# A change to a kernel

A Trainium2 kernel in Tile for eight cores. Each change is traced through the code before it is run; then its result is given, and at the end why.

## The reference

~~~python
import jax, jax.numpy as jnp
from jax import lax
import numpy as np
D_MODEL = 1024
BATCH = 1
SEQ = 1024
DEPTH = 1
N_HEADS = 8
HEAD_DIM = 64
ATTN_WIDTH = N_HEADS * HEAD_DIM
IDX_HEADS = 8
IDX_DIM = 64
TOPK_MAX = 256
Q_BLOCK = 128
CONV_CH = 512
CONV_WIDTH = 31
D_FF = -(-8 * D_MODEL // (3 * 256)) * 256
N_MOD = 6
EPS = 1e-6
kernel_name = "hybrid_dsa_conformer_gated_block"
def _in_split_sizes():
    return [ATTN_WIDTH, ATTN_WIDTH, ATTN_WIDTH,
            IDX_HEADS * IDX_DIM, IDX_DIM, IDX_HEADS,
            2 * CONV_CH, D_MODEL, D_MODEL]
def rmsnorm(x, g):
    xf = x.astype(jnp.float32)
    y = xf * lax.rsqrt(jnp.mean(xf * xf, axis=-1, keepdims=True) + EPS) * g.astype(jnp.float32)
    return y.astype(x.dtype)
def layernorm(x, g, b):
    xf = x.astype(jnp.float32)
    mu = jnp.mean(xf, axis=-1, keepdims=True)
    var = jnp.mean(jnp.square(xf - mu), axis=-1, keepdims=True)
    y = (xf - mu) * lax.rsqrt(var + EPS) * g.astype(jnp.float32) + b.astype(jnp.float32)
    return y.astype(x.dtype)
def modulate(h, shift, scale):
    return h * (1.0 + scale[:, None, :]) + shift[:, None, :]
def dsa_attention(q, k, v, q_idx, k_idx, w_idx):
    B, S = q.shape[0], q.shape[1]
    topk = min(TOPK_MAX, S // 4)
    n_blocks = S // Q_BLOCK
    f32 = jnp.float32
    slopes = jnp.exp2(-8.0 * jnp.arange(1, N_HEADS + 1, dtype=f32) / N_HEADS)
    key_pos = jnp.arange(S)
    k_idx32 = k_idx.astype(f32)
    gather = jax.vmap(lambda arr, ix: arr[ix])
    def one_block(i):
        start = i * Q_BLOCK
        qb = lax.dynamic_slice_in_dim(q, start, Q_BLOCK, axis=1).astype(f32)
        qib = lax.dynamic_slice_in_dim(q_idx, start, Q_BLOCK, axis=1).astype(f32)
        wb = lax.dynamic_slice_in_dim(w_idx, start, Q_BLOCK, axis=1).astype(f32)
        q_pos = start + jnp.arange(Q_BLOCK)
        idx_logits = jnp.einsum('btjd,bsd->btjs', qib, k_idx32) * (IDX_DIM ** -0.5)
        score = jnp.einsum('btj,btjs->bts', wb, jax.nn.relu(idx_logits))
        causal = key_pos[None, :] <= q_pos[:, None]
        score = jnp.where(causal[None], score, -jnp.inf)
        _, sel = lax.top_k(score, topk)
        k_sel = gather(k, sel).astype(f32)
        v_sel = gather(v, sel).astype(f32)
        s = jnp.einsum('bthd,btkhd->bhtk', qb, k_sel) * (HEAD_DIM ** -0.5)
        dist = (q_pos[None, :, None] - sel).astype(f32)
        s = s - slopes[None, :, None, None] * dist[:, None]
        valid = sel <= q_pos[None, :, None]
        s = jnp.where(valid[:, None], s, -jnp.inf)
        p = jax.nn.softmax(s, axis=-1)
        out = jnp.einsum('bhtk,btkhd->bthd', p, v_sel)
        return out.astype(q.dtype)
    outs = lax.map(one_block, jnp.arange(n_blocks))
    return jnp.transpose(outs, (1, 0, 2, 3, 4)).reshape(B, S, N_HEADS * HEAD_DIM)
def conformer_conv(u, w_dw, b_dw, ln_g, ln_b):
    a, g = jnp.split(u, 2, axis=-1)
    z = a * jax.nn.sigmoid(g)
    z = lax.conv_general_dilated(z, w_dw, window_strides=(1,), padding=[(CONV_WIDTH - 1, 0)],
                                 dimension_numbers=('NWC', 'WIO', 'NWC'),
                                 feature_group_count=CONV_CH) + b_dw
    z = layernorm(z, ln_g, ln_b)
    return jax.nn.silu(z)
def setup_float32(seed: int = 0) -> dict:
    key = jax.random.key(0)
    ks = jax.random.split(key, 20)
    n_in = sum(_in_split_sizes())
    def nrm(k, shape, fan_in, gain=1.0):
        return jax.random.normal(k, shape, jnp.float32) * (gain * fan_in ** -0.5)
    def gain_vec(k, shape):
        return 1.0 + 0.02 * jax.random.normal(k, shape, jnp.float32)
    def small(k, shape):
        return 0.02 * jax.random.normal(k, shape, jnp.float32)
    return {
        "x": jax.random.normal(ks[0], (BATCH, SEQ, D_MODEL), jnp.float32),
        "c": jax.random.normal(ks[1], (BATCH, D_MODEL), jnp.float32),
        "norm_mix_g": gain_vec(ks[2], (DEPTH, D_MODEL)),
        "w_in": nrm(ks[3], (DEPTH, D_MODEL, n_in), D_MODEL),
        "w_dw": nrm(ks[4], (DEPTH, CONV_WIDTH, 1, CONV_CH), CONV_WIDTH),
        "b_dw": small(ks[5], (DEPTH, CONV_CH)),
        "conv_ln_g": gain_vec(ks[6], (DEPTH, CONV_CH)),
        "conv_ln_b": small(ks[7], (DEPTH, CONV_CH)),
        "w_attn_proj": nrm(ks[8], (DEPTH, ATTN_WIDTH, D_MODEL), ATTN_WIDTH),
        "w_conv_proj": nrm(ks[9], (DEPTH, CONV_CH, D_MODEL), CONV_CH),
        "w_out": nrm(ks[10], (DEPTH, D_MODEL, D_MODEL), D_MODEL),
        "norm_ffn_g": gain_vec(ks[11], (DEPTH, D_MODEL)),
        "w_ffn_in": nrm(ks[12], (DEPTH, D_MODEL, 2 * D_FF), D_MODEL),
        "w_ffn_out": nrm(ks[13], (DEPTH, D_FF, D_MODEL), D_FF),
        "w_ada": nrm(ks[14], (DEPTH, D_MODEL, N_MOD * D_MODEL), D_MODEL, 0.5),
        "b_ada": small(ks[15], (DEPTH, N_MOD * D_MODEL)),
        "norm_final_g": gain_vec(ks[16], (D_MODEL,)),
    }
def reference_float32(x, c, norm_mix_g, w_in, w_dw, b_dw, conv_ln_g, conv_ln_b, w_attn_proj,
              w_conv_proj, w_out, norm_ffn_g, w_ffn_in, w_ffn_out, w_ada, b_ada, norm_final_g):
    B, S, _ = x.shape
    split_at = list(np.cumsum(_in_split_sizes())[:-1])
    c_act = jax.nn.silu(c)
    for l in range(DEPTH):
        mod = c_act @ w_ada[l] + b_ada[l]
        sh_m, sc_m, g_m, sh_f, sc_f, g_f = jnp.split(mod, N_MOD, axis=-1)
        h = modulate(rmsnorm(x, norm_mix_g[l]), sh_m, sc_m)
        proj = h @ w_in[l]
        q, k, v, qi, ki, wi, u, ga, gb = jnp.split(proj, split_at, axis=-1)
        q = q.reshape(B, S, N_HEADS, HEAD_DIM)
        k = k.reshape(B, S, N_HEADS, HEAD_DIM)
        v = v.reshape(B, S, N_HEADS, HEAD_DIM)
        qi = qi.reshape(B, S, IDX_HEADS, IDX_DIM)
        wi = wi * (IDX_HEADS ** -0.5)
        y_attn = dsa_attention(q, k, v, qi, ki, wi) @ w_attn_proj[l]
        y_conv = conformer_conv(u, w_dw[l], b_dw[l], conv_ln_g[l], conv_ln_b[l]) @ w_conv_proj[l]
        merged = jax.nn.sigmoid(ga) * y_attn + jax.nn.sigmoid(gb) * y_conv
        x = x + g_m[:, None, :] * (merged @ w_out[l])
        h = modulate(rmsnorm(x, norm_ffn_g[l]), sh_f, sc_f)
        a, b = jnp.split(h @ w_ffn_in[l], 2, axis=-1)
        x = x + g_f[:, None, :] * ((jax.nn.silu(a) * b) @ w_ffn_out[l])
    return rmsnorm(x, norm_final_g)
_drawn_inputs = setup_float32
def setup_float32(seed=0):
    import zlib
    import numpy as np
    out = dict(_drawn_inputs(seed))
    spreads = {}
    factors = {'norm_mix_g': 5.052,
     'b_dw': 8.0,
     'conv_ln_g': 24.801,
     'conv_ln_b': 25.67,
     'norm_ffn_g': 8.0,
     'norm_final_g': 8.029}
    for name, (base, spread) in spreads.items():
        noise = np.random.default_rng([zlib.crc32(name.encode()), seed]).standard_normal(out[name].shape)
        drawn = base * np.exp(spread * noise) if base else spread * noise
        out[name] = __import__('jax').numpy.asarray(drawn.astype(out[name].dtype))
    for name, factor in factors.items():
        out[name] = (out[name] * factor).astype(out[name].dtype)
    return out
def setup_inputs():
    return {k: jnp.asarray(v).astype(jnp.bfloat16) for k, v in setup_float32(0).items()}
def reference(**inputs):
    out = reference_float32(**{k: v.astype(jnp.float32) for k, v in inputs.items()})
    return jax.tree.map(lambda v: v.astype(jnp.bfloat16), out)
~~~

## The kernel

This version passes the check below. Lines that stand in the diff are not repeated here, as marked.

~~~python
from concourse import mybir
import concourse.bass as bass
from concourse.masks import make_identity
F32 = mybir.dt.float32
BF = mybir.dt.bfloat16
F16 = mybir.dt.float16
A = mybir.AluOpType
AF = mybir.ActivationFunctionType
AX = mybir.AxisListType
GROUPS = [list(range(8))]
CORES = ("core_a", "core_b", "hbm")
D = 1024
DFF = 2816
# ... lines 14 to 20 stand in the diff
    nc = tc.nc
    out = outs[0]
    pid = nc.partition_id()
    x = ins["x"][0]
    w_in = ins["w_in"][0].rearrange("(j p) n -> p j n", p=128)
    w_fi = ins["w_ffn_in"][0].rearrange("(j p) n -> p j n", p=128)
    w_fo = ins["w_ffn_out"][0].rearrange("(t p) n -> p t n", p=128)
    w_at = ins["w_attn_proj"][0].rearrange("(i p) n -> p i n", p=128)
    w_cv = ins["w_conv_proj"][0].rearrange("(i p) n -> p i n", p=128)
    w_ot = ins["w_out"][0].rearrange("(j p) n -> p j n", p=128)
    with (
        tc.sbuf_pool(name="cst", bufs=1) as cp,
        tc.sbuf_pool(name="wring", bufs=11) as wp,
        tc.sbuf_pool(name="work", bufs=1) as sp,
        tc.psum_pool(name="ps", bufs=2) as pp,
    ):
        def psA(shape, dt=F32):
            return pp.tile(shape, dt, name="psA", tag="psA", bufs=4)
        def psB(shape, dt=F32):
            return pp.tile(shape, dt, name="psB", tag="psB", bufs=2)
        def f4():
# ... lines 42 to 74 stand in the diff
        idh = cp.tile([128, 128], F16, name="idh")
        nc.vector.tensor_copy(idh[:], idb[:])
        onesb = cp.tile([128, 128], BF, name="onesb")
        nc.vector.memset(onesb[:], 1.0)
        onesh = cp.tile([128, 128], F16, name="onesh")
        nc.vector.memset(onesh[:], 1.0)
        nhalf = cp.tile([128, 1], F32, name="nhalf")
        nc.vector.memset(nhalf[:], -0.5)
        row8 = cp.tile([128, 8], F32, name="row8")
        nc.gpsimd.iota(row8[:], [[1, 8]], base=0, channel_multiplier=0, allow_small_or_imprecise_dtypes=True)
        pcol = cp.tile([128, 1], F32, name="pcol")
        nc.gpsimd.iota(pcol[:], [[0, 1]], base=0, channel_multiplier=1, allow_small_or_imprecise_dtypes=True)
        pos = f4()
        nc.gpsimd.iota(pos[:], [[1, 1024]], base=0, channel_multiplier=0, allow_small_or_imprecise_dtypes=True)
        pidf = cp.tile([128, 1], F32, name="pidf")
        nc.vector.tensor_copy(pidf[:], row8[:, bass.ds(pid, 1)])
        qpos = cp.tile([128, 1], F32, name="qpos")
        nc.vector.tensor_scalar(qpos[:], pidf[:], 128.0, pcol[:], A.mult, A.add)
        hflag = cp.tile([128, 1], F32, name="hflag")
        nc.vector.tensor_scalar(hflag[:], pidf[:], 1.0, None, A.min)
        short = cp.tile([128, 1], F32, name="short")
# ... lines 96 to 110 stand in the diff
        nc.vector.tensor_tensor(chl[:, 1:2], ctf[:], chl[:, 0:1], A.subtract)
        modp = cp.tile([128, 48], F32, name="modp")
        emod = cp.tile([128, 8, 48], F32, name="emod")
        mod = cp.tile([128, 6, 8], F32, name="mod")
        def ada_part(src, lo, n, e_ap):
# ... lines 116 to 135 stand in the diff
        ms = cp.tile([128, 2], F32, name="ms")
        nc.scalar.activation(junk[:], xo[:], AF.Square, accum_out=ms[:, 0:1])
        nc.scalar.activation(junk[:32], xh[:], AF.Square, accum_out=ms[:32, 1:2])
        rstd(r_o[:], ms[:, 0:1], 1.0 / D)
        rstd(r_h[:], ms[:32, 1:2], 1.0 / D, 32)
        def diag_hl(r, P, nm):
            hi = cp.tile([P, 1], BF, name=nm + "h")
            lo = cp.tile([P, 1], F32, name=nm + "l")
            nc.vector.tensor_copy(hi[:], r)
            nc.vector.tensor_tensor(lo[:], r, hi[:], A.subtract)
            d = cp.tile([P, 2, P], BF, name=nm + "d")
            nc.vector.tensor_scalar(d[:, 0, :], idb[:P, :P], hi[:], None, A.mult)
            nc.vector.tensor_scalar(d[:, 1, :], idb[:P, :P], lo[:], None, A.mult)
            return d
# ... lines 150 to 159 stand in the diff
                j = g * 4 + jj
                for e in range(2):
                    nc.tensor.matmul(pso[:, jj, :], xo[:, j * 128:(j + 1) * 128], d_o[:, e, :], start=(e == 0), stop=(e == 1))
            for jj in range(4):
                j = g * 4 + jj
                if jj % 2 == 0:
# ... lines 166 to 189 stand in the diff
        def bcast(e_ap, m_ap):
            with tc.collective(replica_groups=GROUPS, shared_outs=[e_ap], sems=1) as cc:
                (recv,) = cc.sems
# ... lines 193 to 209 stand in the diff
            for j in range(8):
                nc.tensor.matmul(ps[:, i, :], wD[:, j, i * 128:(i + 1) * 128], hO(j), start=(j == 0), stop=(j == 7))
        nc.scalar.mul(qiT[:].rearrange("p a b -> p (a b)"), ps[:].rearrange("p a b -> p (a b)"), 0.125)
        wi = cp.tile([128, 8], F32, name="wi_t")
        ps = psA([128, 8])
        for j in range(8):
            nc.tensor.matmul(ps[:], hO(j), wC[:, j, 64:72], start=(j == 0), stop=(j == 7))
        nc.vector.tensor_scalar(wi[:], ps[:], 8.0 ** -0.5, None, A.mult)
        sgn = cp.tile([128, 8], F32, name="sgn")
        wab = cp.tile([128, 8], F32, name="wab")
        nc.scalar.activation(sgn[:], wi[:], AF.Sign)
        nc.vector.tensor_tensor(wab[:], wi[:], sgn[:], A.mult)
# ... lines 222 to 234 stand in the diff
        sc0 = psA([128, 512])
        sc1 = psA([128, 512])
        scps = [sc0, sc1]
        kif = kig[:].rearrange("p r k -> p (r k)")
        for h in range(8):
            pb = (h % 2) * 64
            lg = psB([128, 1024])
            for n in range(2):
                nc.tensor.matmul(lg[:, n * 512:(n + 1) * 512], qiT[pb:pb + 64, h // 2, :], kif[pb:pb + 64, n * 512:(n + 1) * 512], start=True, stop=True)
            rl = h2([128, 1024])
            if h % 2 == 0:
                nc.scalar.activation(rl[:], lg[:], AF.Relu, scale=wab[:, h:h + 1])
                lw = dsg[:, h // 2, :]
            else:
                nc.vector.tensor_scalar(rl[:], lg[:], 0.0, wi[:, h:h + 1], A.max, A.mult)
# ... lines 250 to 255 stand in the diff
        for n in range(2):
            nc.vector.tensor_reduce(tmn[:, n:n + 1], scps[n][:], AX.X, A.min)
            nc.vector.tensor_tensor_reduce(out=score[:, n * 512:(n + 1) * 512], in0=scps[n][:], in1=bias[:, n * 512:(n + 1) * 512],
                                           scale=1.0, scalar=-3.0e38, op0=A.add, op1=A.max, accum_out=tmx[:, n:n + 1])
        mn, mx, rng = st[:, 4:5], st[:, 5:6], st[:, 6:7]
# ... lines 261 to 279 stand in the diff
        nc.vector.tensor_reduce(chi, cm[:, 0:N_BISECT], AX.X, A.max)
        idx = st[:, 11:12]
# ... lines 282 to 288 stand in the diff
        thr = st[:, 12:13]
        oh = cp.tile([128, 8], F32, name="oh")
        nc.vector.tensor_scalar(oh[:], row8[:], idx, None, A.is_equal)
        nc.vector.tensor_tensor_reduce(out=oh[:], in0=oh[:], in1=m8[:], scale=1.0, scalar=0.0, op0=A.mult, op1=A.add, accum_out=thr)
        nc.vector.tensor_tensor(thr, thr, short[:], A.add)
        nc.vector.tensor_scalar(thr, thr, -1.0e29, None, A.max)
# ... lines 295 to 300 stand in the diff
            pg = psA([128, 2, 160])
            for ii in range(2):
                i = g * 2 + ii
                for j in range(8):
                    nc.tensor.matmul(pg[:, ii, :], wU[1][:, j, i * 128:(i + 1) * 128], hT[:, j, :], start=(j == 0), stop=(j == 7))
# ... lines 306 to 313 stand in the diff
        for i in range(4):
            ps = psA([128, 512])
# ... lines 316 to 338 stand in the diff
        nc.vector.bn_aggr(mv[:], bst[:])
        lr = cp.tile([128, 1], F32, name="lr")
        rstd(lr[:], mv[:, 1:2], 1.0)
        zh = cp.tile([128, 512], F16, name="zh")
        nc.vector.tensor_scalar(zh[:], cvp[:].rearrange("p a b -> p (a b)"), mv[:, 0:1], lr[:], A.subtract, A.mult)
        pst = psA([128, 4, 128], F16)
# ... lines 345 to 357 stand in the diff
        nc.sync.dma_start(out=wat[:], in_=w_at)
        mrg = f4()
        for n in range(2):
# ... lines 361 to 371 stand in the diff
            dgm = h2([128, 8, 128])
            for j in range(8):
                nc.gpsimd.tensor_scalar(dgm[:, j, :], idh[:], mod[:, m, j:j + 1], 0.0, A.mult, A.add)
# ... lines 375 to 381 stand in the diff
        oat = cp.tile([128, 512], F16, name="oat")
        kg = kvg[:, :, 0:512].rearrange("p r (i k) -> p i r k", i=4)
        pv = psA([128, 8, 64])
        for h in range(8):
            pb = (h % 2) * 64
            sps = psB([128, 1024])
            for n in range(2):
                nc.tensor.matmul(sps[:, n * 512:(n + 1) * 512], qT[pb:pb + 64, h // 2, :], kg[pb:pb + 64, h // 2, 4 * n:4 * n + 4, :], start=True, stop=True)
            sm = f4()
            slope = 2.0 ** -(h + 1)
            nc.vector.tensor_tensor_reduce(out=sm[:], in0=sps[:], in1=base[:], scale=1.0, scalar=-3.0e38, op0=A.add, op1=A.max, accum_out=nmx[:, h:h + 1])
            nc.vector.tensor_scalar(nmx[:, h:h + 1], nmx[:, h:h + 1], -slope, None, A.mult)
            p = h2([128, 1024])
            nc.scalar.activation(p[:], sm[:], AF.Exp, bias=nmx[:, h:h + 1], scale=slope, accum_out=sums[:, h:h + 1])
            ptp = psA([128, 8, 128], F16)
# ... lines 397 to 403 stand in the diff
            for r in range(8):
                nc.tensor.matmul(pv[:, h, :], pT[:, r, :], kvg[:, r, 512 + h * 64:576 + h * 64], start=(r == 0), stop=(r == 7))
        nc.vector.reciprocal(rinv[:], sums[:])
        nc.vector.tensor_tensor(oat[:].rearrange("p (h d) -> p h d", h=8), pv[:], rinv[:].unsqueeze(2).to_broadcast([128, 8, 64]), A.mult)
        oT = cp.tile([128, 4, 128], F16, name="oT")
        pst = psA([128, 4, 128], F16)
        for i in range(4):
            nc.tensor.transpose(pst[:, i, :], oat[:, i * 128:(i + 1) * 128], idh[:])
        nc.vector.tensor_copy(oT[:], pst[:])
        wot = []
        for n in range(2):
            t = wp.tile([128, 4, 1024], BF, name="wot", tag="w")
            nc.sync.dma_start(out=t[:], in_=w_ot[:, 4 * n:4 * n + 4, :])
            wot.append(t)
        mh = h2([128, 1024])
        t1 = f4()
        for n in range(2):
            sl = slice(n * 512, (n + 1) * 512)
# ... lines 422 to 428 stand in the diff
        for j in range(8):
            nc.tensor.transpose(pst[:, j, :], mh[:, j * 128:(j + 1) * 128], idh[:])
        nc.vector.tensor_copy(mT[:], pst[:])
        x2 = f4()
        for n in range(2):
            sl = slice(n * 512, (n + 1) * 512)
            ps = psA([128, 512])
            for j in range(8):
                nc.tensor.matmul(ps[:], mT[:, j, :], wot[j // 4][:, j % 4, sl], start=(j == 0), stop=(j == 7))
            nc.vector.tensor_tensor(x2[:, sl], ps[:], gmb[:, sl], A.mult)
            nc.vector.tensor_tensor(x2[:, sl], x2[:, sl], xo[:, sl], A.add)
        ms2 = cp.tile([128, 1], F32, name="ms2")
        r2 = cp.tile([128, 1], F32, name="r2")
        nc.scalar.activation(junk[:], x2[:], AF.Square, accum_out=ms2[:])
        rstd(r2[:], ms2[:], 1.0 / D)
        xn2 = h2([128, 1024])
        nc.vector.tensor_scalar(xn2[:], x2[:], r2[:], None, A.mult)
        pst = psA([128, 8, 128], F16)
        for j in range(8):
            nc.tensor.transpose(pst[:, j, :], xn2[:, j * 128:(j + 1) * 128], idh[:])
        h2T = h2([128, 8, 128])
        for j in range(8):
            if j % 2 == 0:
                nc.vector.tensor_scalar(h2T[:, j, :], pst[:, j, :], g2[:, j:j + 1], mod[:, 3, j:j + 1], A.mult, A.add)
            else:
                nc.scalar.activation(h2T[:, j, :], pst[:, j, :], AF.Identity, bias=mod[:, 3, j:j + 1], scale=g2[:, j:j + 1])
        ffT = cp.tile([128, 22, 128], BF, name="ffT")
        wfi = []
        for g in range(6):
            nt = 4 if g < 5 else 2
            wa = wp.tile([128, 8, nt * 128], BF, name="wfa", tag="w")
            nc.sync.dma_start(out=wa[:], in_=w_fi[:, :, g * 512:g * 512 + nt * 128])
            wb = wp.tile([128, 8, nt * 128], BF, name="wfb", tag="w")
            nc.sync.dma_start(out=wb[:], in_=w_fi[:, :, DFF + g * 512:DFF + g * 512 + nt * 128])
            wfi.append((wa, wb))
        wfo = []
        for g in range(6):
            nt = 4 if g < 5 else 2
            t = wp.tile([128, nt, 1024], BF, name="wfo", tag="w")
            nc.sync.dma_start(out=t[:], in_=w_fo[:, 4 * g:4 * g + nt, :])
            wfo.append(t)
        for g in range(6):
            nt = 4 if g < 5 else 2
            pa = psA([128, nt, 128])
            pb_ = psA([128, nt, 128])
            for (wt, ps) in ((wfi[g][0], pa), (wfi[g][1], pb_)):
                for t in range(nt):
                    for j in range(8):
                        nc.tensor.matmul(ps[:, t, :], wt[:, j, t * 128:(t + 1) * 128], h2T[:, j, :], start=(j == 0), stop=(j == 7))
            sl_ = sp.tile([128, 4, 128], F32, name="silu", tag="silu", bufs=2)
            nc.scalar.activation(sl_[:, 0:nt, :], pa[:], AF.Silu)
            nc.vector.tensor_tensor(ffT[:, 4 * g:4 * g + nt, :], sl_[:, 0:nt, :], pb_[:], A.mult)
        yps = psB([128, 1024])
        y = f4()
        for t in range(22):
            for n in range(2):
                nc.tensor.matmul(yps[:, n * 512:(n + 1) * 512], ffT[:, t, :], wfo[t // 4][:, t % 4, n * 512:(n + 1) * 512], start=(t == 0), stop=(t == 21))
        nc.vector.tensor_tensor(y[:], yps[:], gfb[:], A.mult)
        nc.vector.tensor_tensor(y[:], y[:], x2[:], A.add)
        ms3 = cp.tile([128, 1], F32, name="ms3")
        r3 = cp.tile([128, 1], F32, name="r3")
        nc.scalar.activation(junk[:], y[:], AF.Square, accum_out=ms3[:])
        rstd(r3[:], ms3[:], 1.0 / D)
        yo = cp.tile([128, 1024], BF, name="yo")
        nc.vector.scalar_tensor_tensor(yo[:], y[:], r3[:], gfin[:], A.mult, A.mult)
        yg = sp.tile([128, 8, 1024], BF, name="yg", tag="big", bufs=1)
        bcast(yg[:], yo[:])
        ov = out[0].rearrange("(r p) d -> p r d", p=128)
        for n in range(2):
            (nc.sync if n == 0 else nc.scalar).dma_start(out=ov[:, 4 * n:4 * n + 4, :], in_=yg[:, 4 * n:4 * n + 4, :])
~~~

## The check

Each version is built for the chip and then run in the instruction-level simulator with its race detector on. The run must end, and the outputs must be finite and agree with the reference within bounds. A version can fail by a data race, a semaphore race, a deadlock, NaN or inf, wrong values, a read of memory that it has not written, or a refusal by the build. The simulator fills memory that was never written with NaN and refuses most reads of bytes that still belong to an earlier tile. Tile gives a tile its slot at its first write; tiles of one tag take their slots in the order in which the code first writes them, while other ready work may be reordered; a deadlock over slots is found when the kernel is built.

## Change 1, to the kernel above

~~~diff
--- before.py
+++ after.py
@@ -14,7 +14,7 @@
 EPS = 1e-6
 NEG = -1.0e30
 TIE = -1.0e-30
-N_BISECT = 10
+N_BISECT = 11
 def input_shard_spec():
     return {"c": (None, CORES), "w_ada": (None, CORES, None)}
 def kernel(tc, ins, outs):
@@ -42,33 +42,34 @@
             return sp.tile([128, 1024], F32, name="f4", tag="f4", bufs=8)
         def h2(shape):
             return sp.tile(shape, F16, name="h2", tag="h2", bufs=6)
+        def after(d, p):
+            tc.add_manual_dep(d.ins, p.ins.name, mybir.DependencyInfo(mybir.DependencyClass.Sync, mybir.DependencyReason.DATA))
+            return d
         xo = cp.tile([128, D], BF, name="xo")
         xh = cp.tile([32, D], BF, name="xh")
         cT = cp.tile([128, 1], BF, name="cT")
         nc.sync.dma_start(out=cT[:], in_=ins["c"].rearrange("a (p o) -> p (a o)", o=1))
         ada0 = wp.tile([128, 2048], BF, name="ada0", tag="w")
-        ada1 = wp.tile([128, 4096], BF, name="ada1", tag="w")
         nc.sync.dma_start(out=ada0[:], in_=ins["w_ada"][0, :, 0:2048])
+        vecs = cp.tile([72, 128], BF, name="vecs")
+        wdw = cp.tile([31, 512], BF, name="wdw")
+        bdw = cp.tile([1, 512], BF, name="bdw")
+        nc.scalar.dma_start(out=wdw[:], in_=ins["w_dw"][0, :, 0, :])
         nc.scalar.dma_start(out=xo[:], in_=x[bass.ds(pid * 128, 128), :])
+        nc.sync.dma_start(out=vecs[0:48, :], in_=ins["b_ada"][0].rearrange("(m p) -> m p", p=128))
+        nc.sync.dma_start(out=vecs[48:56, :], in_=ins["norm_mix_g"][0].rearrange("(m p) -> m p", p=128))
+        nc.sync.dma_start(out=vecs[56:64, :], in_=ins["norm_ffn_g"][0].rearrange("(m p) -> m p", p=128))
+        nc.sync.dma_start(out=vecs[64:68, :], in_=ins["conv_ln_g"][0].rearrange("(m p) -> m p", p=128))
+        nc.sync.dma_start(out=vecs[68:72, :], in_=ins["conv_ln_b"][0].rearrange("(m p) -> m p", p=128))
+        wC = cp.tile([128, 8, 72], BF, name="wC")
+        nc.sync.dma_start(out=wC[:], in_=w_in[:, :, 2048:2120])
         nc.scalar.dma_start(out=xh[:], in_=x[bass.ds((pid * 128 + 992) % 1024, 32), :])
-        nc.sync.dma_start(out=ada1[:], in_=ins["w_ada"][0, :, 2048:6144])
-        bada = cp.tile([128, 6, 8], BF, name="bada")
-        nc.gpsimd.dma_start(out=bada[:], in_=ins["b_ada"][0].rearrange("(m j p) -> p m j", m=6, p=128))
-        gv = cp.tile([128, 2, 8], BF, name="gv")
-        nc.gpsimd.dma_start(out=gv[:, 0, :], in_=ins["norm_mix_g"][0].rearrange("(j p) -> p j", p=128))
-        nc.gpsimd.dma_start(out=gv[:, 1, :], in_=ins["norm_ffn_g"][0].rearrange("(j p) -> p j", p=128))
-        lnv = cp.tile([128, 2, 4], BF, name="lnv")
-        nc.gpsimd.dma_start(out=lnv[:, 0, :], in_=ins["conv_ln_g"][0].rearrange("(j p) -> p j", p=128))
-        nc.gpsimd.dma_start(out=lnv[:, 1, :], in_=ins["conv_ln_b"][0].rearrange("(j p) -> p j", p=128))
-        wdw = cp.tile([31, 512], BF, name="wdw")
-        nc.gpsimd.dma_start(out=wdw[:], in_=ins["w_dw"][0, :, 0, :])
-        bdw = cp.tile([1, 512], BF, name="bdw")
-        nc.gpsimd.dma_start(out=bdw[:], in_=ins["b_dw"][:, :])
-        gfin = cp.tile([128, D], BF, name="gfin")
-        nc.gpsimd.dma_start(out=gfin[:], in_=ins["norm_final_g"][:].partition_broadcast(128))
-        def wload(src, cols):
+        nc.scalar.dma_start(out=bdw[:], in_=ins["b_dw"][:, :])
+        def wload(src, cols, gate=None):
             t = wp.tile([128, 8, cols], BF, name="wi", tag="w")
-            nc.sync.dma_start(out=t[:], in_=src)
+            d = nc.sync.dma_start(out=t[:], in_=src)
+            if gate is not None:
+                after(d, gate)
             return t
         idb = cp.tile([128, 128], BF, name="idb")
         make_identity(nc, idb[:])
@@ -96,15 +97,13 @@
         nc.vector.tensor_scalar(short[:], qpos[:], 255.5, -1.0e29, A.is_lt, A.mult)
         hi64 = cp.tile([128, 1], F32, name="hi64")
         nc.vector.tensor_scalar(hi64[:], pcol[:], 63.5, 1.0, A.is_gt, A.add)
-        halv = cp.tile([128, 16], F32, name="halv")
-        for i in range(N_BISECT + 2):
-            nc.vector.memset(halv[:, i:i + 1], 2.0 ** -(i + 1))
         def rstd(dst, ms, scale, P=128):
             t = sp.tile([128, 1], F32, name="rt", tag="rt", bufs=2)
             nc.vector.tensor_scalar(t[:P], ms, scale, EPS, A.mult, A.add)
             nc.gpsimd.tensor_tensor(dst, t[:P], nhalf[:P], A.pow)
         ctf = cp.tile([128, 1], F32, name="ctf")
-        nc.scalar.activation(ctf[:], cT[:], AF.Sigmoid)
+        nc.scalar.activation(ctf[:], cT[:], AF.Tanh, scale=0.5)
+        nc.vector.tensor_scalar(ctf[:], ctf[:], 0.5, 0.5, A.mult, A.add)
         nc.vector.tensor_tensor(ctf[:], ctf[:], cT[:], A.mult)
         chl = cp.tile([128, 2], BF, name="chl")
         nc.vector.tensor_copy(chl[:, 0:1], ctf[:])
@@ -116,20 +115,45 @@
             ps = psA([128, n, 2])
             for q in range(n):
                 nc.tensor.matmul(ps[:, q, :], src[:, q * 128:(q + 1) * 128], chl[:], start=True, stop=True)
-            nc.vector.tensor_reduce(modp[:, lo:lo + n], ps[:], AX.X, A.add)
+            pl = nc.vector.tensor_reduce(modp[:, lo:lo + n], ps[:], AX.X, A.add)
             with tc.collective(replica_groups=GROUPS, shared_outs=[e_ap], sems=1) as cc:
                 (recv,) = cc.sems
                 inc = cc.remote_dma_broadcast_einops(e_ap, modp[:, lo:lo + n], remote_sem=recv, repeat="R p f -> S p R f")
                 cc.wait_inc(recv, inc, acquire=[e_ap])
+            return pl
         emod0 = cp.tile([128, 8, 16], F32, name="emod0")
         emod1 = cp.tile([128, 8, 32], F32, name="emod1")
         modf = mod[:].rearrange("p m j -> p (m j)")
-        badaf = bada[:].rearrange("p m j -> p (m j)")
-        ada_part(ada0, 0, 16, emod0[:])
+        pl0 = ada_part(ada0, 0, 16, emod0[:])
+        vps = psA([128, 72], BF)
+        nc.tensor.transpose(vps[:], vecs[:], idb[0:72, 0:72])
+        vT = cp.tile([128, 72], F32, name="vT")
+        nc.vector.tensor_copy(vT[:], vps[:])
         nc.vector.tensor_reduce(modf[:, 0:16], emod0[:].rearrange("p r m -> p m r"), AX.X, A.add)
-        nc.vector.tensor_tensor(modf[:, 0:16], modf[:, 0:16], badaf[:, 0:16], A.add)
+        nc.vector.tensor_tensor(modf[:, 0:16], modf[:, 0:16], vT[:, 0:16], A.add)
         g1 = cp.tile([128, 8], F32, name="g1")
-        nc.vector.scalar_tensor_tensor(g1[:], mod[:, 1, :], 1.0, gv[:, 0, :], A.add, A.mult)
+        nc.vector.scalar_tensor_tensor(g1[:], mod[:, 1, :], 1.0, vT[:, 48:56], A.add, A.mult)
+        wD = wload(w_in[:, :, 1536:2048], 512)
+        wA = wload(w_in[:, :, 512:1024], 512, pl0)
+        wdT = cp.tile([128, 4, 32], F32, name="wdT")
+        wdTh = cp.tile([128, 4, 32], F16, name="wdTh")
+        wps = psA([128, 4, 32], BF)
+        for i in range(4):
+            nc.tensor.transpose(wps[:, i, 0:31], wdw[:, i * 128:(i + 1) * 128], idb[0:31, 0:31])
+        nc.vector.tensor_scalar(wdT[:, :, 0:31], wps[:, :, 0:31], 0.5, None, A.mult)
+        nc.vector.tensor_copy(wdTh[:, :, 0:31], wdT[:, :, 0:31])
+        dgs = []
+        for i in range(4):
+            dg = wp.tile([128, 31, 128], F16, name="dg", tag="w")
+            dgs.append(dg)
+            if i < 2:
+                nc.gpsimd.tensor_tensor(dg[:], idh[:].unsqueeze(1).to_broadcast([128, 31, 128]), wdTh[:, i, 0:31].unsqueeze(2).to_broadcast([128, 31, 128]), A.mult)
+            elif i == 2:
+                for k in range(31):
+                    nc.vector.tensor_scalar(dg[:, k, :], idh[:], wdT[:, i, k:k + 1], None, A.mult)
+            else:
+                for k in range(31):
+                    nc.scalar.activation(dg[:, k, :], idh[:], AF.Copy, scale=wdT[:, i, k:k + 1])
         junk = sp.tile([128, 1024], BF, name="junk", tag="junk", bufs=1)
         r_o = cp.tile([128, 1], F32, name="r_o")
         r_h = cp.tile([32, 1], F32, name="r_h")
@@ -150,10 +174,6 @@
         d_o = diag_hl(r_o[:], 128, "do")
         d_h = diag_hl(r_h[:], 32, "dh")
         hT = cp.tile([128, 8, 160], F16, name="hT")
-        psh = psA([128, 8, 32])
-        for j in range(8):
-            for e in range(2):
-                nc.tensor.matmul(psh[:, j, :], xh[:, j * 128:(j + 1) * 128], d_h[:, e, :], start=(e == 0), stop=(e == 1))
         for g in range(2):
             pso = psA([128, 4, 128])
             for jj in range(4):
@@ -166,24 +186,17 @@
                     nc.scalar.activation(hT[:, j, 32:160], pso[:, jj, :], AF.Identity, bias=mod[:, 0, j:j + 1], scale=g1[:, j:j + 1])
                 else:
                     nc.vector.tensor_scalar(hT[:, j, 32:160], pso[:, jj, :], g1[:, j:j + 1], mod[:, 0, j:j + 1], A.mult, A.add)
-        for j in range(8):
-            nc.vector.tensor_scalar(hT[:, j, 0:32], psh[:, j, :], g1[:, j:j + 1], mod[:, 0, j:j + 1], A.mult, A.add)
         def hO(j):
             return hT[:, j, 32:160]
-        wC = cp.tile([128, 8, 72], BF, name="wC")
-        nc.sync.dma_start(out=wC[:], in_=w_in[:, :, 2048:2120])
-        wA = wload(w_in[:, :, 512:1024], 512)
-        wB = wload(w_in[:, :, 1024:1536], 512)
-        wD = wload(w_in[:, :, 1536:2048], 512)
-        wE = wload(w_in[:, :, 0:512], 512)
-        wU = [wload(w_in[:, :, 2120 + 512 * i:2120 + 512 * (i + 1)], 512) for i in range(2)]
-        wG = [wload(w_in[:, :, 3144 + 512 * i:3144 + 512 * (i + 1)], 512) for i in range(4)]
         kim = cp.tile([128, 128], F16, name="kim")
         ps = psA([128, 128])
         for half in range(2):
             for j in range(8):
                 nc.tensor.matmul(ps[half * 64:half * 64 + 64, :], wC[:, j, 0:64], hO(j), start=(j == 0), stop=(j == 7))
-        nc.scalar.copy(kim[:], ps[:])
+        plk = nc.scalar.copy(kim[:], ps[:])
+        wB = wload(w_in[:, :, 1024:1536], 512, plk)
+        wE = wload(w_in[:, :, 0:512], 512)
+        wU = [wload(w_in[:, :, 2120 + 512 * i:2120 + 512 * (i + 1)], 512) for i in range(2)]
         kig = cp.tile([128, 8, 128], F16, name="kig")
         kvm = cp.tile([128, 1024], F16, name="kvm")
         kvg = sp.tile([128, 8, 1024], F16, name="kvg", tag="big", bufs=1)
@@ -193,17 +206,6 @@
                 inc = cc.remote_dma_broadcast_einops(e_ap, m_ap, remote_sem=recv, repeat="R p f -> S p R f")
                 cc.wait_inc(recv, inc, acquire=[e_ap])
         bcast(kig[:], kim[:])
-        ps = psA([128, 4, 128])
-        for i in range(4):
-            for j in range(8):
-                nc.tensor.matmul(ps[:, i, :], wA[:, j, i * 128:(i + 1) * 128], hO(j), start=(j == 0), stop=(j == 7))
-        nc.scalar.copy(kvm[:, 0:512], ps[:].rearrange("p a b -> p (a b)"))
-        ps = psA([128, 512])
-        for j in range(8):
-            nc.tensor.matmul(ps[:], hO(j), wB[:, j, :], start=(j == 0), stop=(j == 7))
-        nc.vector.tensor_copy(kvm[:, 512:1024], ps[:])
-        bcast(kvg[:], kvm[:])
-        ada_part(ada1, 16, 32, emod1[:])
         qiT = cp.tile([128, 4, 128], F16, name="qiT")
         ps = psA([128, 4, 128])
         for i in range(4):
@@ -222,13 +224,6 @@
         dsg = cp.tile([128, 4, 128], F16, name="dsg")
         for i in range(4):
             nc.vector.tensor_scalar(dsg[:, i, :], idh[:], sgn[:, 2 * i:2 * i + 1], None, A.mult)
-        qT = cp.tile([128, 4, 128], F16, name="qT")
-        ps = psA([128, 4, 128])
-        for i in range(4):
-            for j in range(8):
-                nc.tensor.matmul(ps[:, i, :], wE[:, j, i * 128:(i + 1) * 128], hO(j), start=(j == 0), stop=(j == 7))
-        for i in range(4):
-            nc.vector.tensor_scalar(qT[:, i, :], ps[:, i, :], hi64[:], 0.25 * 4.0 ** i, A.mult, A.mult)
         bias = f4()
         nc.vector.tensor_scalar(bias[:], pos[:], qpos[:], NEG, A.is_gt, A.mult)
         nc.vector.scalar_tensor_tensor(bias[:], pos[:], TIE, bias[:], A.mult, A.add)
@@ -250,6 +245,29 @@
                 lw = idh[:]
             for n in range(2):
                 nc.tensor.matmul(scps[n][:], lw, rl[:, n * 512:(n + 1) * 512], start=(h == 0), stop=(h == 7))
+        ps = psA([128, 4, 128])
+        for i in range(4):
+            for j in range(8):
+                nc.tensor.matmul(ps[:, i, :], wA[:, j, i * 128:(i + 1) * 128], hO(j), start=(j == 0), stop=(j == 7))
+        nc.scalar.copy(kvm[:, 0:512], ps[:].rearrange("p a b -> p (a b)"))
+        ps = psA([128, 512])
+        for j in range(8):
+            nc.tensor.matmul(ps[:], hO(j), wB[:, j, :], start=(j == 0), stop=(j == 7))
+        plv = nc.vector.tensor_copy(kvm[:, 512:1024], ps[:])
+        bcast(kvg[:], kvm[:])
+        ada1 = wp.tile([128, 4096], BF, name="ada1", tag="w")
+        after(nc.sync.dma_start(out=ada1[:], in_=ins["w_ada"][0, :, 2048:6144]), plv)
+        gfin = cp.tile([128, D], BF, name="gfin")
+        nc.sync.dma_start(out=gfin[:], in_=ins["norm_final_g"][:].partition_broadcast(128))
+        wG = [wload(w_in[:, :, 3144 + 512 * i:3144 + 512 * (i + 1)], 512) for i in range(4)]
+        qT = cp.tile([128, 4, 128], F16, name="qT")
+        ps = psA([128, 4, 128])
+        for i in range(4):
+            for j in range(8):
+                nc.tensor.matmul(ps[:, i, :], wE[:, j, i * 128:(i + 1) * 128], hO(j), start=(j == 0), stop=(j == 7))
+        for i in range(4):
+            nc.vector.tensor_scalar(qT[:, i, :], ps[:, i, :], hi64[:], 0.25 * 4.0 ** i, A.mult, A.mult)
+        ada_part(ada1, 16, 32, emod1[:])
         score = f4()
         st = cp.tile([128, 40], F32, name="st")
         tmn, tmx = st[:, 0:2], st[:, 2:4]
@@ -261,19 +279,20 @@
         nc.vector.tensor_tensor(mn, tmn[:, 0:1], tmn[:, 1:2], A.min)
         nc.vector.tensor_tensor(mx, tmx[:, 0:1], tmx[:, 1:2], A.max)
         nc.vector.tensor_tensor(rng, mx, mn, A.subtract)
-        nc.vector.tensor_scalar(rng, rng, 1.0001, 1.0e-30, A.mult, A.add)
-        S = cp.tile([128, 16], F32, name="S_t")
-        nc.vector.tensor_scalar(S[:, 0:N_BISECT + 2], halv[:, 0:N_BISECT + 2], rng, None, A.mult)
+        nc.vector.tensor_scalar(rng, rng, 1.001, 1.0e-30, A.mult, A.add)
+        nc.vector.reciprocal(rng, rng)
+        s16 = h2([128, 1024])
+        nc.vector.tensor_scalar(s16[:], score[:], mn, rng, A.subtract, A.mult)
         mid = st[:, 7:8]
-        nc.vector.tensor_tensor(mid, mn, S[:, 0:1], A.add)
+        nc.vector.memset(mid, 0.5)
         C = cp.tile([128, 16], F32, name="C_t")
         dd = st[:, 8:9]
         for i in range(N_BISECT):
-            nc.vector.tensor_scalar(junk[:], score[:], mid, None, A.is_ge, A.add, accum_out=C[:, i:i + 1])
-            nc.vector.tensor_scalar(dd, C[:, i:i + 1], 255.5, S[:, i:i + 1], A.is_ge, A.mult)
-            nc.vector.scalar_tensor_tensor(mid, dd, S[:, i + 1:i + 2], mid, A.subtract, A.add)
+            nc.vector.tensor_scalar(junk[:], s16[:], mid, None, A.is_ge, A.add, accum_out=C[:, i:i + 1])
+            nc.vector.tensor_scalar(dd, C[:, i:i + 1], 255.5, 0.5 ** (i + 1), A.is_ge, A.mult)
+            nc.vector.scalar_tensor_tensor(mid, dd, 0.5 ** (i + 2), mid, A.subtract, A.add)
         hi = st[:, 9:10]
-        nc.vector.tensor_tensor(hi, mid, S[:, N_BISECT:N_BISECT + 1], A.add)
+        nc.vector.tensor_scalar(hi, mid, 0.5 ** (N_BISECT + 1), None, A.add)
         cm = cp.tile([128, 16], F32, name="cm")
         nc.vector.scalar_tensor_tensor(cm[:, 0:N_BISECT], C[:, 0:N_BISECT], 255.5, C[:, 0:N_BISECT], A.is_lt, A.mult)
         chi = st[:, 10:11]
@@ -282,7 +301,7 @@
         nc.vector.tensor_scalar(idx, chi, -1.0, 255.0, A.mult, A.add)
         nc.vector.tensor_scalar(idx, idx, 7.0, None, A.min)
         wsc = f4()
-        nc.vector.tensor_scalar(wsc[:], score[:], hi, 2 * NEG, A.is_ge, A.mult)
+        nc.vector.tensor_scalar(wsc[:], s16[:], hi, 2 * NEG, A.is_ge, A.mult)
         nc.vector.tensor_tensor(wsc[:], wsc[:], score[:], A.add)
         m8 = cp.tile([128, 8], F32, name="m8")
         nc.vector.max(m8[:], wsc[:])
@@ -295,6 +314,12 @@
         base = f4()
         nc.vector.tensor_scalar(base[:], score[:], thr, NEG, A.is_lt, A.mult)
         nc.vector.tensor_tensor(base[:], base[:], pos[:], A.add)
+        psh = psA([128, 8, 32])
+        for j in range(8):
+            for e in range(2):
+                nc.tensor.matmul(psh[:, j, :], xh[:, j * 128:(j + 1) * 128], d_h[:, e, :], start=(e == 0), stop=(e == 1))
+        for j in range(8):
+            nc.vector.tensor_scalar(hT[:, j, 0:32], psh[:, j, :], g1[:, j:j + 1], mod[:, 0, j:j + 1], A.mult, A.add)
         zT = cp.tile([128, 4, 160], F16, name="zT")
         for g in range(2):
             pa = psA([128, 2, 160])
@@ -306,8 +331,8 @@
                 for j in range(8):
                     nc.tensor.matmul(pa[:, ii, :], wU[0][:, j, i * 128:(i + 1) * 128], hT[:, j, :], start=(j == 0), stop=(j == 7))
             sg = sp.tile([128, 2, 160], F32, name="sg", tag="sg", bufs=2)
-            nc.scalar.activation(sg[:], pg[:], AF.Sigmoid)
-            nc.vector.tensor_tensor(zT[:, 2 * g:2 * g + 2, :], sg[:], pa[:], A.mult)
+            nc.scalar.activation(sg[:], pg[:], AF.Tanh, scale=0.5)
+            nc.vector.scalar_tensor_tensor(zT[:, 2 * g:2 * g + 2, :], sg[:], 1.0, pa[:], A.add, A.mult)
         nc.gpsimd.tensor_scalar(zT[:, :, 0:32], zT[:, :, 0:32], hflag[:], 0.0, A.mult, A.add)
         sga = cp.tile([128, 1024], F16, name="sga")
         sgb = cp.tile([128, 1024], F16, name="sgb")
@@ -316,23 +341,12 @@
             for j in range(8):
                 nc.tensor.matmul(ps[:], hO(j), wG[i][:, j, :], start=(j == 0), stop=(j == 7))
             dst = sga if i < 2 else sgb
-            nc.scalar.activation(dst[:, (i % 2) * 512:(i % 2) * 512 + 512], ps[:], AF.Sigmoid)
-        wdT = cp.tile([128, 4, 31], F32, name="wdT")
-        pst = psA([128, 4, 32], BF)
-        for i in range(4):
-            nc.tensor.transpose(pst[:, i, 0:31], wdw[:, i * 128:(i + 1) * 128], idb[0:31, 0:31])
-        nc.vector.tensor_copy(wdT[:], pst[:, :, 0:31])
+            nc.scalar.activation(dst[:, (i % 2) * 512:(i % 2) * 512 + 512], ps[:], AF.Tanh, scale=0.5)
         cvp = psA([128, 4, 128])
         for i in range(4):
-            dg = wp.tile([128, 31, 128], F16, name="dg", tag="w")
-            for k in range(31):
-                if i < 3:
-                    nc.vector.tensor_scalar(dg[:, k, :], idh[:], wdT[:, i, k:k + 1], None, A.mult)
-                else:
-                    nc.gpsimd.tensor_scalar(dg[:, k, :], idh[:], wdT[:, i, k:k + 1], 0.0, A.mult, A.add)
             nc.tensor.matmul(cvp[:, i, :], onesb[0:1, :], bdw[:, i * 128:(i + 1) * 128], start=True, stop=False)
             for k in range(31):
-                nc.tensor.matmul(cvp[:, i, :], zT[:, i, 2 + k:130 + k], dg[:, k, :], start=False, stop=(k == 30))
+                nc.tensor.matmul(cvp[:, i, :], zT[:, i, 2 + k:130 + k], dgs[i][:, k, :], start=False, stop=(k == 30))
         bst = cp.tile([128, 6], F32, name="bst")
         mv = cp.tile([128, 2], F32, name="mv")
         nc.vector.bn_stats(bst[:], cvp[:].rearrange("p a b -> p (a b)"))
@@ -345,13 +359,13 @@
         for i in range(4):
             nc.tensor.transpose(pst[:, i, :], zh[:, i * 128:(i + 1) * 128], idh[:])
         lnf = cp.tile([128, 2, 4], F32, name="lnf")
-        nc.vector.tensor_copy(lnf[:], lnv[:])
+        nc.vector.tensor_scalar(lnf[:], vT[:, 64:72].rearrange("p (a b) -> p a b", a=2), 0.5, None, A.mult)
         cs = cp.tile([128, 4, 128], F32, name="cs")
         ca = cp.tile([128, 4, 128], F16, name="ca")
         for i in range(4):
-            nc.scalar.activation(cs[:, i, :], pst[:, i, :], AF.Sigmoid, bias=lnf[:, 1, i:i + 1], scale=lnf[:, 0, i:i + 1])
+            nc.scalar.activation(cs[:, i, :], pst[:, i, :], AF.Tanh, bias=lnf[:, 1, i:i + 1], scale=lnf[:, 0, i:i + 1])
             nc.vector.tensor_scalar(ca[:, i, :], pst[:, i, :], lnf[:, 0, i:i + 1], lnf[:, 1, i:i + 1], A.mult, A.add)
-        nc.vector.tensor_tensor(ca[:], ca[:], cs[:], A.mult)
+        nc.vector.scalar_tensor_tensor(ca[:], cs[:], 1.0, ca[:], A.add, A.mult)
         wcv = wp.tile([128, 4, 1024], BF, name="wcv", tag="w")
         nc.sync.dma_start(out=wcv[:], in_=w_cv)
         wat = wp.tile([128, 4, 1024], BF, name="wat", tag="w")
@@ -361,11 +375,11 @@
             ps = psA([128, 512])
             for i in range(4):
                 nc.tensor.matmul(ps[:], ca[:, i, :], wcv[:, i, n * 512:(n + 1) * 512], start=(i == 0), stop=(i == 3))
-            nc.vector.tensor_tensor(mrg[:, n * 512:(n + 1) * 512], ps[:], sgb[:, n * 512:(n + 1) * 512], A.mult)
+            nc.vector.scalar_tensor_tensor(mrg[:, n * 512:(n + 1) * 512], sgb[:, n * 512:(n + 1) * 512], 1.0, ps[:], A.add, A.mult)
         nc.vector.tensor_reduce(modf[:, 16:48], emod1[:].rearrange("p r m -> p m r"), AX.X, A.add)
-        nc.vector.tensor_tensor(modf[:, 16:48], modf[:, 16:48], badaf[:, 16:48], A.add)
+        nc.vector.tensor_tensor(modf[:, 16:48], modf[:, 16:48], vT[:, 16:48], A.add)
         g2 = cp.tile([128, 8], F32, name="g2")
-        nc.vector.scalar_tensor_tensor(g2[:], mod[:, 4, :], 1.0, gv[:, 1, :], A.add, A.mult)
+        nc.vector.scalar_tensor_tensor(g2[:], mod[:, 4, :], 1.0, vT[:, 56:64], A.add, A.mult)
         gmb = cp.tile([128, 1024], F16, name="gmb")
         gfb = cp.tile([128, 1024], F16, name="gfb")
         for (m, dst) in ((2, gmb), (5, gfb)):
@@ -375,7 +389,7 @@
             for n in range(2):
                 ps = psA([128, 512])
                 nc.tensor.matmul(ps[:], onesh[:], dgm[:, 4 * n:4 * n + 4, :], start=True, stop=True)
-                nc.scalar.copy(dst[:, n * 512:(n + 1) * 512], ps[:])
+                nc.scalar.mul(dst[:, n * 512:(n + 1) * 512], ps[:], 0.5 if m == 2 else 1.0)
         nmx = cp.tile([128, 8], F32, name="nmx")
         sums = cp.tile([128, 8], F32, name="sums")
         rinv = cp.tile([128, 8], F32, name="rinv")
@@ -397,7 +411,7 @@
             for r in range(8):
                 nc.tensor.transpose(ptp[:, r, :], p[:, r * 128:(r + 1) * 128], idh[:])
             pT = h2([128, 8, 128])
-            if h % 2 == 0:
+            if h % 3 != 2:
                 nc.vector.tensor_copy(pT[:], ptp[:])
             else:
                 nc.scalar.copy(pT[:], ptp[:])
@@ -422,7 +436,7 @@
             ps = psA([128, 512])
             for i in range(4):
                 nc.tensor.matmul(ps[:], oT[:, i, :], wat[:, i, sl], start=(i == 0), stop=(i == 3))
-            nc.vector.tensor_tensor(t1[:, sl], ps[:], sga[:, sl], A.mult)
+            nc.vector.scalar_tensor_tensor(t1[:, sl], sga[:, sl], 1.0, ps[:], A.add, A.mult)
             nc.vector.tensor_tensor(mh[:, sl], t1[:, sl], mrg[:, sl], A.add)
         mT = h2([128, 8, 128])
         pst = psA([128, 8, 128], F16)
~~~

### Trace

1. The hunks in order.
- `N_BISECT` goes from 10 to 11.
- The load section: `after` adds manual dependencies. `vecs` [72,128] replaces `bada`, `gv` and `lnv`; `wC` loads early; `ada1` and `gfin` move later; `wload` takes a gate.
- `halv` goes; `ctf` uses Tanh.
- `ada_part` returns `pl`. `vecs` is transposed into `vps` and copied to `vT`. `wD` and `wA` load early, and four `dg` tiles (tag "w") are built early on GpSimd, VectorE and ScalarE.
- `psh` and `hT[:, j, 0:32]` move to just before `zT`.
- The `wB`, `wE`, `wU` loads follow `plk`. The k/v projections, `ada1`, `wG` and `qT` move behind the score heads.
- The bisection runs on `s16`, an F16 tile of tag h2.
- Sigmoid becomes Tanh with factors of 0.5 in `wdT`, `lnf` and `gmb`. The `pT` copies split by `h % 3`.

2. `vecs` and `vT`. Are all 72 rows written before the transpose? Rows 0:48, 48:56, 56:64, 64:68 and 68:72 are written, 72 in all. Row m of `b_ada` holds elements 128m to 128m+127, so `vT[p, m]` is `b_ada[128m+p]`. This matches the old `"(m j p) -> p m j"` with column 8m+j. `vT[:, 48:56]` is norm_mix_g, 56:64 is norm_ffn_g, and 64:72 viewed as a=2 is conv gain then conv bias. The transposed output has 72 two-byte elements, an even unit-step run, so every pair is an aligned word. `idb[0:72, 0:72]` fits the 72 input partitions. Closed.

3. `wps[:, i, 0:31]` has an odd count. The Trainium skill's PSUM page says that an odd 2-byte transpose zeroes the half-word after its last element. Here that is column 31 of block i, because each block starts at 64i bytes. All readers take 0:31 of `wps`, `wdT` and `wdTh`, so the padding is never read. Closed by `wdT[:, :, 0:31]`.

4. The diagonal tiles. On GpSimd, `idh` as [128,1,128] and `wdTh` as [128,31,1] both broadcast to [128,31,128]; all operands are SBUF F16. VectorE and ScalarE use the F32 `wdT` as a [128,1] scalar. For ScalarE, `AF.Copy, scale=wdT[...]` has a pointer scale, which ACTIVATE accepts for scale; the bias is left at its default. Rounding the weight to F16 first gives the same product with 1.0. The convolution reads `dgs[i][:, k, :]`, written for k=0 to 30. `idh` is written by a printed line above. Closed.

5. Tag "w", 11 slots of 8192 bytes. First-write order: `ada0`, `wD`, `wA`, `dg0` to `dg3`, `wB`, `wE`, `wU0`, `wU1` fill 11. `ada1` is the twelfth and needs `ada0`, released after `pl0`'s matmuls. `wG0` can take `wD` (done after `qiT`), `wG1` takes `wA`, `wG2` takes `wB`, `wG3` takes `wE` after `qT`. Would a strict ring give `wG2` the slot of `dg0`, used only after the `wG` matmuls? Tile allocates from a free pool, so a slot released by `wB` serves while the `dg` tiles remain live. `qT` and the k/v projections need no `wG`. Later `wcv`, `wat` and the rest find `ada1`, `wU` and `wG` released. No cycle.

6. The gates. `wA` waits for `pl0`, which needs `ada0`, loaded earlier on the same queue. `wB` waits for `plk`, which needs `wC` and `hT`, both independent of `wB`. `ada1` waits for `plv`, which needs `wA` and `wB`, issued earlier on sync. `wG` comes behind `ada1`, and `ada1` does not need `wG`. In `after`, the dependent is the first argument, the same direction as an edge from a queued instruction to the one it follows. The edges only add order. Closed.

7. psA, four banks. `sc0` and `sc1` stay live until the `score` reduction, now across two k/v tiles, the `qT` tile and the second `ada_part` tile. Those four are each evacuated by a copy or reduce that does not need `score`, so two remaining banks suffice. psB is two tiles of two banks; the total is eight. Closed.

8. The later `hT[:, j, 0:32]`. `hO` reads only 32:160, and the first full read, `hT[:, j, :]` in the `zT` matmuls, follows the moved writes. `xh` and `d_h` are not rewritten. Closed. Collectives keep their order: `emod0`, `kig`, `kvg`, `emod1`, `yg`, the same on all cores.

9. The Tanh algebra. Sigmoid is 0.5(1+tanh(x/2)). `zT` is twice z, while `wdT` is halved and the `bdw` matmul is not, so the convolution is right. `lnf` halved gives `ca` = v/2 and tanh(v/2), so `(cs+1)*ca` is silu(v). `mrg` and `t1` are both doubled, and `gmb` carries 0.5 for m == 2 only. `ctf` is restored by 0.5, 0.5. Closed.

10. Bisection. With `mid` = 0.5, trip 0 moves by ±0.25, trip 5 by ±2^-7, trip 10 by ±2^-12. Then `hi` = `mid` + 2^-12, a multiple of 2^-11. F16 spacing in [0.5,1) is 2^-11, so grid points are exact. The largest normalised value is about 1/1.001, below 1. Rounding is monotone, so elements with `s16 >= hi` are a top set, and `C` and `wsc` use the same comparison. The threshold is taken from the F32 `score`, and `m8` supplies the remaining rank up to 8. A bin of 2^-11 of the range holds only a few of 1024 scores, fewer than with ten steps. `short` rows fall to -1e29 as earlier.

11. Masked scores in `s16`. `bias` holds -1e30, so `(score - mn) * rng` is hugely negative and exceeds F16. Does this poison anything? If it becomes -inf, the reads are `is_ge` comparisons, giving 0, and 0 times 2*NEG is 0; `wsc` adds the F32 `score`. No arithmetic combines the infinity itself, and saturation gives the same comparisons. The check names the outputs as what must be finite; whether the simulator objects to an intermediate infinity is not shown. The Trainium skill does not say what the conversion yields.

12. `s16` in tag h2 (six slots) is live from the normalisation to `wsc`; the `rl` tiles have finished by then and `dgm` comes later. SBUF growth is some hundreds of bytes: `vecs` 256, `vT` 288, `wdTh` 256, less the removed small tiles. `reciprocal(rng, rng)` is elementwise in place. `gfin` is a plain bf16 broadcast source, legal on a sync DMA. Closed.

13. No data fault follows from the printed lines. The riskiest new access is the F16 write of masked values to `s16`, closed for the results by `A.is_ge` in the count and `wsc` lines. Next is the slot demand of `wG2` and `wG3`, closed by the release of `wB` and `wE`. The forecast is a pass, with the overflow to infinity on the way as the main remaining risk.

Verdict before the run: it passes the check (chance of passing: 64 in 100).

### Result

The version produced NaN or inf.

~~~text
concourse.bass_interp.WorkerFailure: Worker process crashed during simulation: 1 (exit code 1), 2 (exit code 1), 3 (exit code 1), 4 (exit code 1), 5 (exit code 1), 6 (exit code 1), 7 (exit code 1), 8 (exit code 1)
Worker 1 raised bass_rust.NonfiniteError: h2_636 has 122816 nonfinite elements, 93.701171875%
(The other workers' errors are in this exception's `raised`, and on stderr.)
~~~

## Trying a fix

Step 11 named this overflow; the h2 tile in `h2_636` is `s16`. Rows of `pid` 0 hold p+1 causal keys, 8256 altogether, so 131072 - 8256 = 122816 masked elements, the message's 93.7%. Clamping at `mn` before the F16 write removes them.

~~~diff
--- before.py
+++ after.py
@@ -282,6 +282,8 @@
         nc.vector.tensor_scalar(rng, rng, 1.001, 1.0e-30, A.mult, A.add)
         nc.vector.reciprocal(rng, rng)
+        wsc = f4()
+        nc.vector.tensor_scalar(wsc[:], score[:], mn, mn, A.max, A.subtract)
         s16 = h2([128, 1024])
-        nc.vector.tensor_scalar(s16[:], score[:], mn, rng, A.subtract, A.mult)
+        nc.vector.tensor_scalar(s16[:], wsc[:], rng, None, A.mult)
         mid = st[:, 7:8]
         nc.vector.memset(mid, 0.5)
@@ -301,5 +303,4 @@
         nc.vector.tensor_scalar(idx, chi, -1.0, 255.0, A.mult, A.add)
         nc.vector.tensor_scalar(idx, idx, 7.0, None, A.min)
-        wsc = f4()
         nc.vector.tensor_scalar(wsc[:], s16[:], hi, 2 * NEG, A.is_ge, A.mult)
         nc.vector.tensor_tensor(wsc[:], wsc[:], score[:], A.add)
~~~

Masked elements become 0 in F32 before normalising, so `s16` stays within [0, 1). Every tested `mid` is at least 2^-11, as is `hi`, so zeros are never counted. `wsc` lends its tile earlier, adding no f4 tile and keeping the tag's order; its later rewrite waits for the `s16` write. The remaining risk is a race or value fault that the early crash hid. Chance of passing: 83 in 100.

The patched version passed the check.

The pass confirms the clamp and the reuse of `wsc`; the patched version was not run on a chip. It cures what the check refuses: the F16 write receives no infinity, and no check is loosened. Since the infinities fed only comparisons, the outputs should be the same with and without the clamp. Clamping before the multiply also spares the F32 product when the range is tiny. The patch gives up no part of the change; it adds one VectorE instruction and makes the first write of `wsc` earlier. The printed lines show no second F16 write of masked scores.

## Why change 1 failed

The deciding rule comes from the message: a nonfinite value in an intermediate tile stops the run when a later VectorE instruction reads it, whatever that read makes of it. F16 ends at 65504. Before the change the masked scores stayed in F32 tiles such as `score`, which hold -1e30, and only the 0/1 results of the comparison went into `junk`.

On a chip the -inf would feed only `is_ge` comparisons against finite thresholds, so only the checker objects (chip not run).

The trace in hindsight. Step 11 had the place and the arithmetic: "`(score - mn) * rng` is hugely negative and exceeds F16". It then leaned on "The check names the outputs as what must be finite" and on the harmlessness of `A.is_ge`, and left open whether an intermediate infinity stops the run. That asked whether the results would be wrong, while the check also lists "NaN or inf" as a failure of its own, without limiting it to the outputs. `s16 = h2([128, 1024])` is F16, `NEG = -1.0e30`, and the `bias` line masks with `A.is_gt, A.mult`; with the line that writes `s16`, these make the overflow certain, for any ordinary range, on every core.

Step 13 repeated the error by ranking a certain overflow as a remaining risk. The counts rechecked in steps 2, 5 and 10 hold: 72 rows, 11 first tiles, steps down to 2^-12.

To carry over. When a change moves masked scores, or any values of wide range, into an F16 tile, multiply the largest magnitude (here the mask constant) through and compare it with 65504 at the write; a later use that only compares does not excuse an infinity under this checker.
